# A change to a kernel

A Trainium2 kernel in Tile for eight cores. Each change is traced through the code before it is run; then its result is given, and at the end why.

## The inputs

From the reference program:

~~~python
D_MODEL = 1024
BATCH = 1
SEQ = 512
DEPTH = 2
D_MIX = D_MODEL
HEAD_DIM = 64
H_FOX = 6
FOX_W = H_FOX * HEAD_DIM
CONV_GROUPS = 4
CONV_W = CONV_GROUPS * HEAD_DIM
CONV_K = 3
H_MLA = 6
Q_LORA = 256
KV_LORA = 256
QK_NOPE = 64
QK_ROPE = 32
V_DIM = 64
MLA_W = H_MLA * V_DIM
N_OUT_HEADS = D_MIX // HEAD_DIM
IN_W = 3 * FOX_W + H_FOX + 3 * CONV_W + Q_LORA + KV_LORA + QK_ROPE
ROPE_THETA = 10000.0
Q_BLOCK = 128
D_FF = 2816
N_EXPERTS = 8
TOP_K = 2
D_EXPERT = 3584
MOE_BLOCK = 128
N_DENSE = (DEPTH + 1) // 2
N_MOE = DEPTH // 2
ALPHA = (2 * DEPTH) ** 0.25
BETA = (8 * DEPTH) ** -0.25
LN_EPS = 1e-5
RMS_EPS = 1e-6
kernel_name = 'hybrid_fox_conv_mla_deepnorm_moe'
_drawn_inputs = setup_float32
def setup_float32(seed: int = 0) -> dict:
    key = jax.random.key(0)
    ks = jax.random.split(key, 24)
    def nrm(k, shape, scale):
        return jax.random.normal(k, shape, jnp.float32) * scale
    return {
        'x': nrm(ks[0], (BATCH, SEQ, D_MODEL), 1.0),
        'c': nrm(ks[1], (BATCH, D_MODEL), 1.0),
        'w_mod': nrm(ks[2], (DEPTH, D_MODEL, 6 * D_MODEL), 0.3 * D_MODEL ** -0.5),
        'b_mod': nrm(ks[3], (DEPTH, 6 * D_MODEL), 0.02),
        'w_in': nrm(ks[4], (DEPTH, D_MODEL, IN_W), D_MODEL ** -0.5),
        'b_fgate': jnp.linspace(1.0, 5.0, H_FOX, dtype=jnp.float32)[None, :] + nrm(ks[5], (DEPTH, H_FOX), 0.1),
        'w_conv': nrm(ks[6], (DEPTH, CONV_K, CONV_W), CONV_K ** -0.5),
        'q_norm_g': 1.0 + nrm(ks[7], (DEPTH, Q_LORA), 0.02),
        'kv_norm_g': 1.0 + nrm(ks[8], (DEPTH, KV_LORA), 0.02),
        'w_uq': nrm(ks[9], (DEPTH, Q_LORA, H_MLA * (QK_NOPE + QK_ROPE)), Q_LORA ** -0.5),
        'w_ukv': nrm(ks[10], (DEPTH, KV_LORA, H_MLA * (QK_NOPE + V_DIM)), KV_LORA ** -0.5),
        'head_norm_g': 1.0 + nrm(ks[11], (DEPTH, D_MIX), 0.02),
        'w_o': nrm(ks[12], (DEPTH, D_MIX, D_MODEL), BETA * D_MIX ** -0.5),
        'ln1_g': 1.0 + nrm(ks[13], (DEPTH, D_MODEL), 0.02),
        'ln1_b': nrm(ks[14], (DEPTH, D_MODEL), 0.02),
        'ln2_g': 1.0 + nrm(ks[15], (DEPTH, D_MODEL), 0.02),
        'ln2_b': nrm(ks[16], (DEPTH, D_MODEL), 0.02),
        'ffn_w_gate': nrm(ks[17], (N_DENSE, D_MODEL, D_FF), D_MODEL ** -0.5),
        'ffn_w_up': nrm(ks[18], (N_DENSE, D_MODEL, D_FF), D_MODEL ** -0.5),
        'ffn_w_down': nrm(ks[19], (N_DENSE, D_FF, D_MODEL), BETA * D_FF ** -0.5),
        'router_w': nrm(ks[20], (N_MOE, D_MODEL, N_EXPERTS), D_MODEL ** -0.5),
        'exp_w_gate': nrm(ks[21], (N_MOE, N_EXPERTS, D_MODEL, D_EXPERT), D_MODEL ** -0.5),
        'exp_w_up': nrm(ks[22], (N_MOE, N_EXPERTS, D_MODEL, D_EXPERT), D_MODEL ** -0.5),
        'exp_w_down': nrm(ks[23], (N_MOE, N_EXPERTS, D_EXPERT, D_MODEL), BETA * D_EXPERT ** -0.5),
    }
def setup_float32(seed=0):
    import zlib
    import numpy as np
    out = dict(_drawn_inputs(seed))
    spreads = {}
    factors = {'q_norm_g': 8.0, 'kv_norm_g': 5.372, 'head_norm_g': 4.138}
    for name, (base, spread) in spreads.items():
        noise = np.random.default_rng([zlib.crc32(name.encode()), seed]).standard_normal(out[name].shape)
        drawn = base * np.exp(spread * noise) if base else spread * noise
        out[name] = jnp.asarray(drawn.astype(out[name].dtype))
    for name, factor in factors.items():
        out[name] = (out[name] * factor).astype(out[name].dtype)
    return out
def setup_inputs():
    return {k: jnp.asarray(v).astype(jnp.bfloat16) for k, v in setup_float32(0).items()}
~~~

## The kernel

This version passes the check below. Parts that the changes do not touch are left out, as marked.

~~~python
# ... lines 1 to 9 stand in the diff
ALPHA = 4.0 ** 0.25
GROUPS = [list(range(8))]
CORES = ("core_a", "core_b", "hbm")
def input_shard_spec():
    return {
        "x": (None, CORES, None),
        "w_mod": (None, None, CORES),
        "ffn_w_gate": (None, None, CORES),
        "ffn_w_up": (None, None, CORES),
        "ffn_w_down": (None, CORES, None),
        "exp_w_gate": (None, None, None, CORES),
        "exp_w_up": (None, None, None, CORES),
# ... lines 22 to 28 stand in the diff
    for p in range(3):
        for a in range(2):
            for j in range(3):
                base[32 * j + 2 * p + a, 256 + p * 128 + a * 64:256 + p * 128 + (a + 1) * 64] = 1.0
    mask = np.zeros((8, 128, 512), np.float32)
    for r in range(8):
        q = r * 64 + np.arange(64)
        m = np.where(np.arange(512)[None, :] <= q[:, None], 0.0, -1e30)
        mask[r, 0:64] = m
        mask[r, 64:128] = m
    inv = 10000.0 ** (-np.arange(0, 32, 2, dtype=np.float32) / np.float32(32))
    ang = np.arange(512, dtype=np.float32)[None, :] * inv[:, None].astype(np.float32)
    cos, sin = np.cos(ang), np.sin(ang)
    rope = np.zeros((8, 32, 2, 64), np.float32)
    for r in range(8):
        s = slice(r * 64, r * 64 + 64)
        rope[r, 0:16, 0] = cos[:, s]
# ... lines 46 to 82 stand in the diff
        for n, cnt in (("ln1_g", 16), ("ln1_b", 16), ("ln2_g", 16), ("ln2_b", 16), ("head_norm_g", 16),
                       ("q_norm_g", 4), ("kv_norm_g", 4)):
            nc.sync.dma_start(out=vecB[o:o + cnt, :], in_=ins[n].rearrange("l (k p) -> (l k) p", p=128))
            VB[n] = o
            o += cnt
        nc.sync.dma_start(out=vecB[o:o + 12, :], in_=ins["w_conv"].rearrange("l j (t p) -> (l j t) p", p=128))
# ... lines 89 to 98 stand in the diff
            w = {}
            w["in"] = wp.tile([128, 8, 2470], BF16, name="w_in", tag="w_in")
            src = ins["w_in"][l].rearrange("(k p) n -> p k n", p=128)
            for k in range(8):
                nc.sync.dma_start(out=w["in"][:, k, :], in_=src[:, k, :])
            w["uq"] = wp.tile([128, 2, 576], BF16, name="w_uq")
            nc.sync.dma_start(out=w["uq"][:], in_=ins["w_uq"][l].rearrange("(k p) n -> p k n", p=128))
            w["ukv"] = wp.tile([128, 2, 768], BF16, name="w_ukv")
            nc.sync.dma_start(out=w["ukv"][:], in_=ins["w_ukv"][l].rearrange("(k p) n -> p k n", p=128))
            w["o"] = wp.tile([128, 8, 1024], BF16, name="w_o", tag="w_o")
# ... lines 109 to 122 stand in the diff
        V.tensor_copy(idb[:], base[:, 0:128])
        blk = cp.tile([128, 128], BF16, name="blk")
# ... lines 125 to 130 stand in the diff
        V.memset(onesb[:], 1.0 / 1024)
        ones256 = cp.tile([128, 128], BF16, name="ones256")
        V.memset(ones256[:], 1.0 / 256)
        eps_ln = cp.tile([128, 1], F32, name="eps_ln")
        V.memset(eps_ln[:], 1e-5)
        eps_rms = cp.tile([128, 1], F32, name="eps_rms")
        V.memset(eps_rms[:], 1e-6)
        bfg32 = cp.tile([6, 2], F32, name="bfg32")
        V.tensor_copy(bfg32[:], bfg[:])
        pA = ps([128, 104], BF16)
        nc.tensor.transpose(pA[:], vecA[:], idb[0:104, 0:104])
        vA = cp.tile([128, 104], F32, name="vA")
        V.tensor_copy(vA[:], pA[:])
        pB = ps([128, 100], BF16)
# ... lines 145 to 152 left out
        xT = sp2.tile([128, 8, 64], F32, name="xT")
# ... lines 154 to 163 left out
        for l in range(2):
# ... lines 165 to 172 left out
            with tc.collective(replica_groups=GROUPS, shared_outs=[every[:]], sems=1) as cc:
                inc = cc.remote_dma_broadcast_einops(every[:], mine[:], remote_sem=cc.sems[0], repeat="R p f -> S p R f")
                cc.wait_inc(cc.sems[0], inc, acquire=[every[:]])
# ... lines 176 to 180 left out
        def chunk(l, c):
            return mods[l][:, c * 8:(c + 1) * 8]
        def bc(v, n=64):
            return v.unsqueeze(2).to_broadcast([v.shape[0], v.shape[1], n])
        def combine(g, b, scale, shift, name):
            A = cp.tile([128, 8], F32, name=name + "A")
            B = cp.tile([128, 8], F32, name=name + "B")
            V.tensor_tensor(A[:], g, scale, op=ALU.mult)
            V.tensor_tensor(B[:], b, scale, op=ALU.mult)
            V.tensor_tensor(B[:], B[:], shift, op=ALU.add)
            return A[:], B[:]
        def affine(n, A, B):
            h32 = sp.tile([128, 8, 64], F32, name="h32")
            V.tensor_tensor(h32[:], n, bc(A), op=ALU.mult)
            V.tensor_tensor(h32[:], h32[:], bc(B), op=ALU.add)
            hi = sp2.tile([128, 8, 64], F16, name="h_hi")
# ... lines 197 to 203 stand in the diff
            for k in range(8):
                mm(pm[:], lhsT=ones32[:], rhs=r[:, k, :], start=(k == 0), stop=(k == 7))
            mean = sp.tile([128, 64], F32, name="ln_mean")
            V.tensor_copy(mean[:], pm[:])
            V.tensor_tensor(r[:], r[:], mean[:].unsqueeze(1).to_broadcast([128, 8, 64]), op=ALU.subtract)
            sq = sp.tile([128, 8, 64], BF16, name="ln_sq")
            S.activation(sq[:], r[:], ACT.Square)
            pv = ps([128, 64])
            for k in range(8):
                mm(pv[:], lhsT=onesb[:], rhs=sq[:, k, :], start=(k == 0), stop=(k == 7))
            rstd = sp.tile([128, 64], F32, name="ln_rstd")
            S.activation(rstd[:], pv[:], ACT.Ln, bias=eps_ln[:])
            S.activation(rstd[:], rstd[:], ACT.Exp, scale=-0.5)
            V.tensor_tensor(r[:], r[:], rstd[:].unsqueeze(1).to_broadcast([128, 8, 64]), op=ALU.mult)
            return r
        def residual(n, g, b):
            x = sp2.tile([128, 8, 64], F32, name="xT")
# ... lines 221 to 223 left out
        def mixer(l, w, h32, hhi):
# ... lines 225 to 313 left out
            for src in (lhi, llo):
                for k in range(2):
                    mm(pVM[:], lhsT=src[:, 2 + k, :], rhs=ukv[:, k, :, 64:128], start=(i == 0), stop=(i == 3))
                    i += 1
            km = sp.tile([96, 6, 64], F16, name="km")
            V.tensor_copy(km[0:64], pKM[:])
            S.copy(vs[:, 384:768], pVM[:].rearrange("p h d -> p (h d)"))
            kr1 = sp.tile([96, 64], F32, name="kr1")
            kr2 = sp.tile([96, 64], F32, name="kr2")
            V.tensor_tensor(kr1[64:96], pR[64:96, :], rope[64:96, 0, :], op=ALU.mult)
            V.tensor_tensor(kr2[64:96], pR[96:128, :], rope[64:96, 1, :], op=ALU.mult)
            V.tensor_tensor(km[64:96], kr1[64:96].unsqueeze(1).to_broadcast([32, 6, 64]),
                            kr2[64:96].unsqueeze(1).to_broadcast([32, 6, 64]), op=ALU.add)
# ... lines 327 to 333 stand in the diff
                rs = cc.sems[0]
                for dst, src in ((lfa[:], lf[:]), (hla[:], halo[:]),
                                 (kfa[:].rearrange("p r a f -> p r (a f)"), kf[:].rearrange("p a f -> p (a f)")),
                                 (kma[:].rearrange("p r a f -> p r (a f)"), km[:].rearrange("p a f -> p (a f)")),
                                 (vsa[:], vs[:])):
                    tot += cc.remote_dma_broadcast_einops(dst, src, remote_sem=rs, repeat="R p f -> S p R f")
                cc.wait_inc(rs, tot, acquire=[kfa[:], kma[:], vsa[:], lfa[:], hla[:]])
            pQ = ps([128, 3, 64])
            for t in range(3):
                proj(pQ[:, t, :], t * 128, 128)
            qf = sp.tile([128, 3, 64], F16, name="qf")
            S.copy(qf[:], pQ[:])
            pQM = ps([128, 6, 64])
            for h in range(6):
                i = 0
                for src in (lhi, llo):
                    for k in range(2):
                        mm(pQM[:, h, :], lhsT=wq[:, k, h, :], rhs=src[:, k, :], start=(i == 0), stop=(i == 3))
                        i += 1
            qm = sp.tile([96, 6, 64], F16, name="qm")
            S.copy(qm[0:64], pQM[0:64])
            qr1 = sp.tile([96, 6, 64], F32, name="qr1")
            qr2 = sp.tile([96, 6, 64], F32, name="qr2")
            V.tensor_tensor(qr1[64:96], pQM[64:96], rope[64:96, 0, :].unsqueeze(1).to_broadcast([32, 6, 64]), op=ALU.mult)
# ... lines 358 to 368 stand in the diff
            V.tensor_tensor_scan(out=Fc[:], data0=mixer.ones6[:], data1=lfa[:].rearrange("p r f -> p (r f)"), initial=0.0,
                                 op0=ALU.mult, op1=ALU.add)
            G = sp.tile([6, 512], F32, name="G", tag="G")
            V.tensor_scalar(G[:], Fc[:], -8.0, None, op0=ALU.mult)
            V.tensor_copy(fst[0:6, :], G[:])
            V.tensor_tensor(G[:], G[:], fst[0:6, :], op=ALU.subtract)
            V.tensor_copy(fst[32:38, :], G[:])
            gm = sp.tile([6, 512], BF16, name="gm")
            V.tensor_copy(gm[:], G[:])
            V.tensor_tensor(fst[64:70, :], G[:], gm[:], op=ALU.subtract)
            oT = sp.tile([128, 8, 64], F32, name="oT")
            pOs = []
            for grp in range(2):
                pO = ps([128, 6, 64])
                pOs.append(pO)
                for p in range(3):
                    pS_ = ps([128, 8, 64])
                    for a in range(2):
                        o_ = pS_[a * 64:(a + 1) * 64]
                        if grp == 0:
                            mm(o_, lhsT=qf[a * 64:(a + 1) * 64, p, :], rhs=kfa[a * 64:(a + 1) * 64, :, p, :],
                               start=True, stop=False, skip_group_check=True)
                        else:
                            mm(o_, lhsT=qm[:, 2 * p + a, :], rhs=kma[:, :, 2 * p + a, :], start=True, stop=True)
# ... lines 393 to 399 stand in the diff
                    V.tensor_scalar(mx[:], mx[:], -sc, None, op0=ALU.mult)
                    pr = sp2.tile([128, 512], F16, name="pr")
                    S.activation(pr[:], sm[:], ACT.Exp, bias=mx[:], scale=sc)
                    pT = ps([64, 8, 128], F16)
                    for r in range(8):
                        nc.tensor.transpose(pT[:, r, :], pr[:, r * 64:(r + 1) * 64], id16[:])
                    pt = sp2.tile([64, 8, 128], F16, name="pt")
                    V.tensor_copy(pt[:], pT[:])
                    for a in range(2):
                        h = 2 * p + a
                        hv = grp * 384 + h * 64
                        for r in range(8):
                            mm(pO[0:64, h, :], lhsT=vsa[:, r, hv:hv + 64], rhs=pt[:, r, a * 64:(a + 1) * 64],
# ... lines 413 to 418 left out
                for a in range(2):
                    t0 = 0 if grp == 0 else 5
                    V.tensor_tensor(oT[a * 64:(a + 1) * 64, t0:t0 + 3, :],
                                    pO[0:64].rearrange("p (t a) f -> p a t f", a=2)[:, a],
                                    rd[:].rearrange("p (t a) f -> p a t f", a=2)[:, a], op=ALU.mult)
            V.tensor_copy(hz[:, 1:9, :], hla[:])
            V.tensor_copy(u[:, :, 0:2], hz[:, bass.ds(pid, 1), :].rearrange("p o (t j) -> p (o t) j", t=2))
            cw = vec("w_conv", l, 6)
            for t in range(2):
                cv = sp2.tile([128, 64], F32, name="cv")
                V.tensor_scalar(cv[:], u[:, t, 0:64], cw[:, t:t + 1], None, op0=ALU.mult)
                V.scalar_tensor_tensor(out=cv[:], in0=u[:, t, 1:65], scalar=cw[:, 2 + t:3 + t], in1=cv[:], op0=ALU.mult, op1=ALU.add)
                V.scalar_tensor_tensor(out=cv[:], in0=u[:, t, 2:66], scalar=cw[:, 4 + t:5 + t], in1=cv[:], op0=ALU.mult, op1=ALU.add)
                V.tensor_tensor(oT[:, 3 + t, :], cv[:], bg[:, t, :], op=ALU.mult)
            osq = sp.tile([128, 8, 64], BF16, name="osq")
# ... lines 434 to 440 stand in the diff
            on = sp.tile([128, 8, 64], F16, name="on")
            V.tensor_tensor(on[:], oT[:], ors[:], op=ALU.mult)
            pY = ps([128, 8, 64])
            for m in range(8):
                for t in range(8):
                    mm(pY[:, m, :], lhsT=w["o"][:, t, m * 128:(m + 1) * 128], rhs=on[:, t, :], start=(t == 0), stop=(t == 7))
            return pY
        hz = cp.tile([128, 9, 4], F32, name="hz")
        V.memset(hz[:], 0.0)
# ... lines 450 to 456 stand in the diff
            with tc.collective(replica_groups=GROUPS, shared_outs=outs_, sems=1) as cc:
                tot = cc.remote_dma_broadcast_einops(ha[:].rearrange("p r k f -> p r (k f)"), hhi[:].rearrange("p k f -> p (k f)"),
                                                     remote_sem=cc.sems[0], repeat="R p f -> S p R f")
                if extra is not None:
                    tot += cc.remote_dma_broadcast_einops(extra[0][:].rearrange("p r k f -> p r (k f)"),
                                                          extra[1][:].rearrange("p k f -> p (k f)"),
                                                          remote_sem=cc.sems[0], repeat="R p f -> S p R f")
                cc.wait_inc(cc.sems[0], tot, acquire=outs_)
            return ha
        def reduce_scatter(send):
            recv = ap.tile([128, 8, 512], F16, name="recv", tag="vsa")
            with tc.collective(replica_groups=GROUPS, shared_outs=[recv[:]], sems=1) as cc:
                inc = cc.remote_dma_broadcast_einops(recv[:], send[:], remote_sem=cc.sems[0], rearrange="R p S f -> S p R f")
                cc.wait_inc(cc.sems[0], inc, acquire=[recv[:]])
            pY = ps([128, 8, 64])
# ... lines 472 to 491 stand in the diff
        pY = mixer(0, W0, h32, hhi)
        n = layer_norm(pY[:], 0, chunk(0, 2), xT)
        A, B = combine(vec("ln1_g", 0, 8), vec("ln1_b", 0, 8), chunk(0, 4), chunk(0, 3), "c0")
# ... lines 495 to 509 stand in the diff
        A, B = combine(vec("ln2_g", 0, 8), vec("ln2_b", 0, 8), chunk(1, 1), chunk(1, 0), "c1")
        h32, hhi = affine(n[:], A, B)
        xT = residual(n, vec("ln2_g", 0, 8), vec("ln2_b", 0, 8))
        pY = mixer(1, W1, h32, hhi)
        n = layer_norm(pY[:], 1, chunk(1, 2), xT)
# ... lines 515 to 587 stand in the diff
        nc.sync.dma_start(out=outs[0][0].rearrange("(r p) d -> p r d", p=64), in_=xa[:])
~~~

## The check

Each version is built for the chip and then run in the instruction-level simulator with its race detector on. The run must end, and the outputs must be finite and agree with the reference within bounds. A version can fail by a data race, a semaphore race, a deadlock, NaN or inf, wrong values, a read of memory that it has not written, or a refusal by the build. The simulator fills memory that was never written with NaN and refuses most reads of bytes that still belong to an earlier tile. Tile gives a tile its slot at its first write; tiles of one tag take their slots in the order in which the code first writes them, while other ready work may be reordered; a deadlock over slots is found when the kernel is built. The race detector takes semaphore waits and drains, with what follows from them, as order. Queue order serves between TensorE's matmuls and transposes, except in the row-tile case below; on another engine it does not order a compute instruction's write after an earlier compute instruction's read, whatever the distance. It also counts as data races, when nothing orders them, two engines on one PSUM bank and 32-partition quadrant, reads included; two matmuls from different row tiles of one tiling mode into one bank and quadrant; and two Pool instructions in which different Q7 cores both read or both write the same 16 partitions, the cores being counted from each operand's start partition. A wait on an engine's compute instruction covers its earlier compute instructions. Most reads of SBUF or PSUM bytes last written under another tensor's name are refused, padding included.

## Change 1, to the kernel above

~~~diff
--- before.py
+++ after.py
@@ -1,9 +1,12 @@
 import numpy as np
 from concourse import mybir
+from concourse.dve_ops import TENSOR_MUL_SAT
 import concourse.bass as bass
 F32 = mybir.dt.float32
 F16 = mybir.dt.float16
 BF16 = mybir.dt.bfloat16
+I32 = mybir.dt.int32
+U32 = mybir.dt.uint32
 ACT = mybir.ActivationFunctionType
 ALU = mybir.AluOpType
 AX = mybir.AxisListType
@@ -22,7 +25,11 @@
         "exp_w_down": (None, None, CORES, None),
     }
 def _tables():
-    base = np.zeros((128, 640), np.float32)
+    base = np.zeros((128, 1232), np.float32)
+    base[0:64, 640:704] = np.triu(np.ones((64, 64)), 1)
+    base[:, 704:712] = np.arange(8)
+    base[0:64, 712:720] = np.arange(64)[:, None] + 64 * np.arange(8)[None, :]
+    base[:, 720:1232] = np.arange(512)
     base[:, 0:128] = np.eye(128)
     base[0:64, 128:192] = 1.0 / 64
     base[64:128, 192:256] = 1.0 / 64
@@ -46,37 +53,43 @@
         rope[r, 16:32, 0] = cos[:, s]
         rope[r, 0:16, 1] = sin[:, s]
         rope[r, 16:32, 1] = sin[:, s]
-    return base, mask.astype(np.float32), rope.astype(np.float32)
+    sio = np.zeros((8, 64, 128), np.float32) + 128 * np.arange(8)[:, None, None] + np.arange(128)
+    return base, mask.astype(np.float32), rope.astype(np.float32), sio.astype(np.float32)
 def kernel(tc, ins, outs):
     nc = tc.nc
     pid = nc.partition_id()
-    base_np, mask_np, rope_np = _tables()
+    base_np, mask_np, rope_np, sio_np = _tables()
     t_base = nc.inline_tensor(base_np, name="tbase")
     t_mask = nc.inline_tensor(mask_np, name="tmask")
     t_rope = nc.inline_tensor(rope_np, name="trope")
+    t_sio = nc.inline_tensor(sio_np, name="tsio")
     from contextlib import ExitStack
     with ExitStack() as st:
         cp = st.enter_context(tc.sbuf_pool(name="const", bufs=1))
-        wp = st.enter_context(tc.sbuf_pool(name="wts", bufs=1))
-        ap = st.enter_context(tc.sbuf_pool(name="act", bufs=1))
-        sp = st.enter_context(tc.sbuf_pool(name="small", bufs=1))
-        sp2 = st.enter_context(tc.sbuf_pool(name="small2", bufs=2))
+        eb = st.enter_context(tc.sbuf_pool(name="eb", bufs=2))
         pp = st.enter_context(tc.psum_pool(name="ps", bufs=8))
+        st1 = ExitStack()
+        wp = st1.enter_context(tc.sbuf_pool(name="wts", bufs=1))
+        ap = st1.enter_context(tc.sbuf_pool(name="act", bufs=1))
+        sp = st1.enter_context(tc.sbuf_pool(name="small", bufs=1))
+        sp2 = st1.enter_context(tc.sbuf_pool(name="small2", bufs=2))
+        def big():
+            return eb.tile([128, 11264], BF16, name="eb", tag="eb")
         def ps(shape, dt=F32):
             return pp.tile(shape, dt, tag="ps", name="ps")
         mm = nc.tensor.matmul
         V = nc.vector
         S = nc.scalar
         nc.scalar.preload_act_table_set("natural_log_exp_and_others")
-        x_tok = ap.tile([64, 1024], BF16, name="x_tok")
+        x_tok = ap.tile([64, 1024], BF16, name="x_tok", tag="xtok")
         nc.sync.dma_start(out=x_tok[:], in_=ins["x"][0])
         vecA = cp.tile([104, 128], BF16, name="vecA")
         nc.sync.dma_start(out=vecA[96:104, :], in_=ins["c"][0].rearrange("(k p) -> k p", p=128))
         nc.sync.dma_start(out=vecA[0:96, :], in_=ins["b_mod"].rearrange("l (g p) -> (l g) p", p=128))
-        base = cp.tile([128, 640], F32, name="base")
+        base = cp.tile([128, 1232], F32, name="base")
         nc.sync.dma_start(out=base[:], in_=t_base[:, :])
-        wm = [wp.tile([128, 8, 768], BF16, name="wmod0", tag="wmod")]
-        nc.sync.dma_start(out=wm[0][:], in_=ins["w_mod"][0].rearrange("(k p) n -> p k n", p=128))
+        wm = [big()[:, 0:6144].rearrange("p (k n) -> p k n", k=8)]
+        nc.sync.dma_start(out=wm[0], in_=ins["w_mod"][0].rearrange("(k p) n -> p k n", p=128))
         vecB = cp.tile([100, 128], BF16, name="vecB")
         o = 0
         VB = {}
@@ -89,10 +102,12 @@
         VB["w_conv"] = o
         bfg = cp.tile([6, 2], BF16, name="bfg")
         nc.sync.dma_start(out=bfg[:], in_=ins["b_fgate"].rearrange("l h -> h l"))
-        mask = cp.tile([128, 512], F32, name="mask")
+        mask = ap.tile([128, 512], F32, name="mask")
         nc.sync.dma_start(out=mask[:], in_=t_mask[bass.ds(pid, 1), :, :].rearrange("o p f -> (o p) f"))
         rope = cp.tile([96, 2, 64], F32, name="rope")
         nc.sync.dma_start(out=rope[64:96], in_=t_rope[bass.ds(pid, 1)].rearrange("o p a f -> (o p) a f"))
+        siota = cp.tile([64, 128], F32, name="siota")
+        nc.sync.dma_start(out=siota[:], in_=t_sio[bass.ds(pid, 1)].rearrange("o p f -> (o p) f"))
         rtr = cp.tile([128, 8, 8], BF16, name="rtr")
         nc.sync.dma_start(out=rtr[:], in_=ins["router_w"][0].rearrange("(k p) e -> p k e", p=128))
         def load_mixer_weights(l):
@@ -109,14 +124,27 @@
             nc.sync.dma_start(out=w["o"][:], in_=ins["w_o"][l].rearrange("(k p) n -> p k n", p=128))
             return w
         W0 = load_mixer_weights(0)
-        wm.append(wp.tile([128, 8, 768], BF16, name="wmod1", tag="wmod"))
-        nc.sync.dma_start(out=wm[1][:], in_=ins["w_mod"][1].rearrange("(k p) n -> p k n", p=128))
-        wfg = wp.tile([128, 8, 352], BF16, name="wfg", tag="wfg")
-        nc.sync.dma_start(out=wfg[:], in_=ins["ffn_w_gate"][0].rearrange("(k p) n -> p k n", p=128))
-        wfu = wp.tile([128, 8, 352], BF16, name="wfu", tag="wfu")
-        nc.sync.dma_start(out=wfu[:], in_=ins["ffn_w_up"][0].rearrange("(k p) n -> p k n", p=128))
-        wfd = wp.tile([88, 4, 1024], BF16, name="wfd", tag="wfd")
-        nc.sync.dma_start(out=wfd[:], in_=ins["ffn_w_down"][0].rearrange("(j p) n -> p j n", p=88))
+        wm.append(big()[:, 0:6144].rearrange("p (k n) -> p k n", k=8))
+        nc.sync.dma_start(out=wm[1], in_=ins["w_mod"][1].rearrange("(k p) n -> p k n", p=128))
+        ffn = big()
+        wfg = ffn[:, 0:2816].rearrange("p (k n) -> p k n", k=8)
+        wfu = ffn[:, 2816:5632].rearrange("p (k n) -> p k n", k=8)
+        wfd = ffn[:, 5632:8704].rearrange("p (j n) -> p j n", j=3)
+        nc.sync.dma_start(out=wfg, in_=ins["ffn_w_gate"][0].rearrange("(k p) n -> p k n", p=128))
+        nc.sync.dma_start(out=wfu, in_=ins["ffn_w_up"][0].rearrange("(k p) n -> p k n", p=128))
+        nc.sync.dma_start(out=wfd[:, 0:2], in_=ins["ffn_w_down"][0][0:256].rearrange("(j p) n -> p j n", p=128))
+        nc.sync.dma_start(out=wfd[0:96, 2], in_=ins["ffn_w_down"][0][256:352])
+        def load_expert(e, t):
+            wgu = t[:, 0:7168].rearrange("p (k n) -> p k n", k=8)
+            wd = t[:, 7168:11264].rearrange("p (j n) -> p j n", j=4)
+            nc.sync.dma_start(out=wgu[:, :, 0:448], in_=ins["exp_w_gate"][0, e].rearrange("(k p) n -> p k n", p=128))
+            up = ins["exp_w_up"][0, e].rearrange("(k p) n -> p k n", p=128)
+            nc.sync.dma_start(out=wgu[:, :, 512:896], in_=up[:, :, 0:384])
+            nc.sync.dma_start(out=wgu[:, :, 448:512], in_=up[:, :, 384:448])
+            nc.sync.dma_start(out=wd[:, 0:3], in_=ins["exp_w_down"][0, e, 0:384].rearrange("(j p) n -> p j n", p=128))
+            nc.gpsimd.memset(wd[64:128, 3], 0.0)
+            nc.sync.dma_start(out=wd[0:64, 3], in_=ins["exp_w_down"][0, e, 384:448])
+            return wgu, wd
         id16 = cp.tile([128, 128], F16, name="id16")
         V.tensor_copy(id16[:], base[:, 0:128])
         idb = cp.tile([128, 128], BF16, name="idb")
@@ -125,6 +153,15 @@
         V.tensor_copy(blk[:], base[:, 128:256])
         sel = cp.tile([96, 3, 128], BF16, name="sel")
         V.tensor_copy(sel[:], base[0:96, 256:640].rearrange("p (a b) -> p a b", a=3))
+        tri = cp.tile([64, 64], BF16, name="tri")
+        V.tensor_copy(tri[:], base[0:64, 640:704])
+        one1 = cp.tile([64, 64], BF16, name="one1")
+        V.memset(one1[:], 1.0)
+        ones8 = cp.tile([64, 8], F32, name="ones8")
+        V.memset(ones8[:], 1.0)
+        iota8 = base[0:64, 704:712]
+        tokid = base[0:64, 712:720]
+        tiota = base[:, 720:1232]
         ones32 = cp.tile([128, 128], F32, name="ones32")
         V.memset(ones32[:], 1.0 / 1024)
         onesb = cp.tile([128, 128], BF16, name="onesb")
@@ -197,7 +234,7 @@
             V.tensor_copy(hi[:], h32[:])
             return h32, hi
         def layer_norm(y, l, gate, xT):
-            r = sp.tile([128, 8, 64], F32, name="ln_r")
+            r = sp.tile([128, 8, 64], F32, name="ln_r", tag="Fc")
             V.tensor_tensor(r[:], y, bc(gate), op=ALU.mult)
             V.scalar_tensor_tensor(out=r[:], in0=xT[:], scalar=ALPHA, in1=r[:], op0=ALU.mult, op1=ALU.add)
             pm = ps([128, 64])
@@ -327,7 +364,7 @@
             kfa = ap.tile([128, 8, 3, 64], F16, name="kfa")
             kma = ap.tile([96, 8, 6, 64], F16, name="kma")
             vsa = ap.tile([64, 8, 768], F16, name="vsa", tag="vsa")
-            lfa = ap.tile([6, 8, 64], F32, name="lfa")
+            lfa = ap.tile([6, 8, 64], F32, name="lfa", tag="xtok")
             hla = ap.tile([128, 8, 4], F32, name="hla")
             with tc.collective(replica_groups=GROUPS, shared_outs=[kfa[:], kma[:], vsa[:], lfa[:], hla[:]], sems=1) as cc:
                 tot = 0
@@ -358,11 +395,11 @@
             V.tensor_tensor(qr2[64:96], pQM[96:128], rope[64:96, 1, :].unsqueeze(1).to_broadcast([32, 6, 64]), op=ALU.mult)
             V.tensor_tensor(qm[64:96], qr1[64:96], qr2[64:96], op=ALU.add)
             Fc = sp.tile([6, 512], F32, name="Fc", tag="Fc")
-            ones6 = cp.tile([6, 512], F32, name="ones6")
+            ones6 = ap.tile([6, 512], F32, name="ones6")
             if l == 0:
                 V.memset(ones6[:], 1.0)
                 mixer.ones6 = ones6
-                fst = cp.tile([96, 512], BF16, name="fst")
+                fst = ap.tile([96, 512], BF16, name="fst")
                 V.memset(fst[:], 0.0)
                 mixer.fst = fst
             fst = mixer.fst
@@ -393,7 +430,7 @@
                     if grp == 0:
                         mm(pS_[:], lhsT=sel[:, p, :], rhs=fst[:], start=False, stop=True, skip_group_check=True)
                     sc = 0.125 if grp == 0 else 96.0 ** -0.5
-                    sm = sp2.tile([128, 512], F32, name="sm")
+                    sm = sp2.tile([128, 512], F32, name="sm", tag="sm")
                     V.tensor_tensor(sm[:], pS_[:].rearrange("p r f -> p (r f)"), mask[:], op=ALU.add)
                     mx = sp2.tile([128, 1], F32, name="mx")
                     V.reduce_max(mx[:], sm[:], axis=AX.X)
@@ -434,7 +471,7 @@
             S.activation(osq[:], oT[:], ACT.Square)
             pN = ps([128, 8, 64])
             mm(pN[:], lhsT=blk[:], rhs=osq[:], start=True, stop=True)
-            ors = sp.tile([128, 8, 64], F32, name="ors")
+            ors = sp.tile([128, 8, 64], F32, name="ors", tag="G")
             S.activation(ors[:], pN[:], ACT.Ln, bias=eps_rms[:])
             S.activation(ors[:], ors[:], ACT.Exp, scale=-0.5)
             V.tensor_tensor(ors[:], ors[:], bc(vec("head_norm_g", l, 8)), op=ALU.mult)
@@ -450,7 +487,7 @@
         ones16 = cp.tile([128, 64], F16, name="ones16")
         V.memset(ones16[:], 1.0)
         def exchange_h(hhi, extra=None):
-            ha = ap.tile([128, 8, 8, 64], F16, name="ha")
+            ha = ap.tile([128, 8, 8, 64], F16, name="ha", tag="vsa")
             outs_ = [ha[:]]
             if extra is not None:
                 outs_.append(extra[0][:])
@@ -472,20 +509,18 @@
             for r in range(8):
                 mm(pY[:], lhsT=id16[:], rhs=recv[:, r, :], start=(r == 0), stop=(r == 7))
             return pY
-        def gate_up(wg, wu, ha, n, width, wts=None):
-            t = sp.tile([128, 4, 512], F16, name="t_ff")
-            for j in range(n):
+        def ffn_hidden(wg, wu, ha):
+            t = sp.tile([128, 3, 512], F16, name="t_ff")
+            for j, width in enumerate((128, 128, 96)):
                 pg = ps([128, 8, 64])
                 pu = ps([128, 8, 64])
+                c0 = j * 128
                 for k in range(8):
-                    mm(pg[0:width], lhsT=wg[:, k, j * width:(j + 1) * width], rhs=ha[:, :, k, :], start=(k == 0), stop=(k == 7))
+                    mm(pg[0:width], lhsT=wg[:, k, c0:c0 + width], rhs=ha[:, :, k, :], start=(k == 0), stop=(k == 7))
                 for k in range(8):
-                    mm(pu[0:width], lhsT=wu[:, k, j * width:(j + 1) * width], rhs=ha[:, :, k, :], start=(k == 0), stop=(k == 7))
-                sg = sp2.tile([128, 512], F32, name="sg")
+                    mm(pu[0:width], lhsT=wu[:, k, c0:c0 + width], rhs=ha[:, :, k, :], start=(k == 0), stop=(k == 7))
+                sg = sp2.tile([128, 512], F32, name="sg", tag="sm")
                 S.activation(sg[0:width], pg[0:width].rearrange("p r f -> p (r f)"), ACT.Silu)
-                if wts is not None:
-                    V.tensor_tensor(sg[0:width].rearrange("p (r f) -> p r f", r=8), sg[0:width].rearrange("p (r f) -> p r f", r=8),
-                                    wts[0:width], op=ALU.mult)
                 V.tensor_tensor(t[0:width, j, :], sg[0:width], pu[0:width].rearrange("p r f -> p (r f)"), op=ALU.mult)
             return t
         h32, hhi = affine(xT[:], chunk(0, 1), chunk(0, 0))
@@ -495,15 +530,16 @@
         h32, hhi = affine(n[:], A, B)
         xT = residual(n, vec("ln1_g", 0, 8), vec("ln1_b", 0, 8))
         W1 = load_mixer_weights(1)
+        EW = [load_expert(e, big()) for e in range(2)]
         nc.scalar.preload_act_table_set("silu_and_others")
         ha = exchange_h(hhi)
-        t = gate_up(wfg, wfu, ha, 4, 88)
+        t = ffn_hidden(wfg, wfu, ha)
         nc.scalar.preload_act_table_set("natural_log_exp_and_others")
-        send = wp.tile([128, 8, 8, 64], F16, name="send", tag="wmod")
+        send = ap.tile([128, 8, 8, 64], F16, name="send")
         for m in range(8):
             pd = ps([128, 8, 64])
-            for j in range(4):
-                mm(pd[:], lhsT=wfd[:, j, m * 128:(m + 1) * 128], rhs=t[0:88, j, :], start=(j == 0), stop=(j == 3))
+            for j, width in enumerate((128, 128, 96)):
+                mm(pd[:], lhsT=wfd[0:width, j, m * 128:(m + 1) * 128], rhs=t[0:width, j, :], start=(j == 0), stop=(j == 2))
             (V.tensor_copy if m % 2 else S.copy)(send[:, :, m, :], pd[:])
         pY = reduce_scatter(send[:].rearrange("p s m f -> p s (m f)"))
         n = layer_norm(pY[:], 0, chunk(0, 5), xT)
@@ -515,73 +551,194 @@
         A, B = combine(vec("ln1_g", 1, 8), vec("ln1_b", 1, 8), chunk(1, 4), chunk(1, 3), "c2")
         h32, hhi = affine(n[:], A, B)
         xT = residual(n, vec("ln1_g", 1, 8), vec("ln1_b", 1, 8))
+        xT1 = cp.tile([128, 8, 64], F32, name="xT1")
+        nc.gpsimd.tensor_copy(xT1[:], xT[:])
+        pay = cp.tile([64, 4], F32, name="pay")
+        htok = cp.tile([64, 1024], BF16, name="htok")
         pl = ps([64, 8])
         for k in range(8):
             mm(pl[:], lhsT=hhi[:, k, :], rhs=rtr[:, k, :], start=(k == 0), stop=(k == 7))
+        pT = ps([64, 8, 128], F16)
+        for k in range(8):
+            nc.tensor.transpose(pT[:, k, :], hhi[:, k, :], id16[:])
         lg = sp.tile([64, 8], F32, name="lg")
         V.tensor_copy(lg[:], pl[:])
         m8 = sp.tile([64, 8], F32, name="m8")
         V.max(out=m8[:], in_=lg[:])
-        w1 = sp.tile([64, 4], F32, name="w1")
+        mi = sp.tile([64, 8], U32, name="mi")
+        V.max_index(out=mi[:], in_max=m8[:], in_values=lg[:])
+        w1 = sp.tile([64, 2], F32, name="w1")
         V.tensor_tensor(w1[:, 0:1], m8[:, 1:2], m8[:, 0:1], op=ALU.subtract)
         S.activation(w1[:, 1:2], w1[:, 0:1], ACT.Exp)
-        V.tensor_scalar(w1[:, 2:3], w1[:, 1:2], 1.0, None, op0=ALU.add)
-        V.reciprocal(w1[:, 2:3], w1[:, 2:3])
-        V.tensor_tensor(w1[:, 3:4], w1[:, 1:2], w1[:, 2:3], op=ALU.mult)
-        wa = sp.tile([64, 8], F32, name="wa")
-        V.tensor_scalar(wa[:], lg[:], m8[:, 0:1], w1[:, 2:3], op0=ALU.is_equal, op1=ALU.mult)
-        wb = sp.tile([64, 8], F32, name="wb")
-        V.tensor_scalar(wb[:], lg[:], m8[:, 1:2], w1[:, 3:4], op0=ALU.is_equal, op1=ALU.mult)
-        V.tensor_tensor(wa[:], wa[:], wb[:], op=ALU.add)
-        wrep = sp.tile([64, 8, 128], F16, name="wrep", tag="G")
-        V.tensor_copy(wrep[:], wa[:].unsqueeze(2).to_broadcast([64, 8, 128]))
-        pw = ps([128, 8, 64])
+        S.copy(htok[:], pT[:].rearrange("p k f -> p (k f)"))
+        V.tensor_copy(pay[:, 0:2], mi[:, 0:2])
+        V.tensor_scalar(pay[:, 2:3], w1[:, 1:2], 1.0, None, op0=ALU.add)
+        V.reciprocal(pay[:, 2:3], pay[:, 2:3])
+        V.tensor_tensor(pay[:, 3:4], w1[:, 1:2], pay[:, 2:3], op=ALU.mult)
+        st1.close()
+        mp = st.enter_context(tc.sbuf_pool(name="moe", bufs=1))
+        sp = st.enter_context(tc.sbuf_pool(name="small3", bufs=1))
+        sp2 = st.enter_context(tc.sbuf_pool(name="small4", bufs=2))
+        EW += [load_expert(e, mp.tile([128, 11264], BF16, name=f"eb{e}")) for e in (2, 3)]
+        pall = sp.tile([64, 8, 4], F32, name="pall")
+        hall = mp.tile([64, 8, 1024], BF16, name="hall", tag="send")
+        nc.scalar.preload_act_table_set("silu_and_others")
+        with tc.collective(replica_groups=GROUPS, shared_outs=[pall[:], hall[:]], sems=2) as cc:
+            i0 = cc.remote_dma_broadcast_einops(pall[:], pay[:], remote_sem=cc.sems[0], repeat="R p f -> S p R f")
+            i1 = cc.remote_dma_broadcast_einops(hall[:], htok[:], remote_sem=cc.sems[1], repeat="R p f -> S p R f")
+            cc.wait_inc(cc.sems[0], i0, acquire=[pall[:]])
+            cc.wait_inc(cc.sems[1], i1, acquire=[hall[:]])
+        mk = sp.tile([64, 2, 8, 8], F32, name="mk")
+        for c in range(2):
+            V.tensor_tensor(mk[:, c], iota8.unsqueeze(1).to_broadcast([64, 8, 8]),
+                            pall[:, :, c:c + 1].to_broadcast([64, 8, 8]), op=ALU.is_equal)
+        mall = sp.tile([64, 8, 8], BF16, name="mall")
+        V.tensor_tensor(mall[:], mk[:, 0], mk[:, 1], op=ALU.add)
+        pP = ps([64, 8, 8])
+        mm(pP[:], lhsT=tri[:], rhs=mall[:], start=True, stop=False, skip_group_check=True)
+        for R in range(7):
+            mm(pP[:, R + 1:8, :], lhsT=one1[0:64, 0:64], rhs=mall[:, R, :].unsqueeze(1).to_broadcast([64, 7 - R, 8]),
+               start=False, stop=(R == 6), skip_group_check=True)
+        pC = ps([64, 8])
+        for R in range(8):
+            mm(pC[:], lhsT=one1[0:64, 0:64], rhs=mall[:, R, :], start=(R == 0), stop=(R == 7))
+        tot = sp.tile([64, 3, 8], F32, name="tot")
+        V.tensor_copy(tot[:, 0], pC[:])
+        V.tensor_tensor_scan(out=tot[:, 1], data0=ones8[:], data1=tot[:, 0], initial=0.0, op0=ALU.mult, op1=ALU.add)
+        V.tensor_tensor(tot[:, 1], tot[:, 1], tot[:, 0], op=ALU.subtract)
+        V.tensor_scalar(tot[:, 2], tot[:, 0], 1.0, None, op0=ALU.max)
+        cnt = sp.tile([1, 2, 8], I32, name="cnt")
+        V.tensor_copy(cnt[:], tot[0:1, 1:3])
+        pos = sp.tile([64, 8, 8], F32, name="pos")
+        V.tensor_tensor(pos[:], pP[:], tot[:, 1].unsqueeze(1).to_broadcast([64, 8, 8]), op=ALU.add)
+        sl = sp.tile([64, 2, 8], F32, name="sl")
+        for c in range(2):
+            V.tensor_tensor(mk[:, c], mk[:, c], pos[:], op=ALU.mult)
+        V.tensor_reduce(sl[:], mk[:], axis=AX.X, op=ALU.add)
+        oh1 = sp.tile([64, 8, 128], BF16, name="oh1", tag="oh1")
+        oh = sp.tile([64, 8, 128], BF16, name="oh", tag="oh")
+        for R in range(8):
+            V.tensor_scalar(oh1[:, R, :], siota[:], sl[:, 0, R:R + 1], None, op0=ALU.is_equal)
+            V.scalar_tensor_tensor(out=oh[:, R, :], in0=siota[:], scalar=sl[:, 1, R:R + 1], in1=oh1[:, R, :],
+                                   op0=ALU.is_equal, op1=ALU.add)
+        xb = sp.tile([128, 8, 128], BF16, name="xb", tag="xb")
+        for half in range(2):
+            px = ps([128, 4, 128])
+            for kk in range(4):
+                k = half * 4 + kk
+                for R in range(8):
+                    mm(px[:, kk, :], lhsT=hall[:, R, k * 128:(k + 1) * 128], rhs=oh[:, R, :], start=(R == 0), stop=(R == 7))
+            (S.copy if half else V.tensor_copy)(xb[:, half * 4:half * 4 + 4, :], px[:])
+        wtk = sp.tile([64, 8, 4], F16, name="wtk")
+        nc.gpsimd.memset(wtk[:], 0.0)
+        nc.gpsimd.tensor_copy(wtk[:, :, 0], tokid)
+        nc.gpsimd.tensor_copy(wtk[:, :, 1], pall[:, :, 3])
+        nc.gpsimd.tensor_tensor(wtk[:, :, 3], pall[:, :, 2], pall[:, :, 3], op=ALU.subtract)
+        pI = ps([128, 2])
+        for R in range(8):
+            mm(pI[:], lhsT=oh[:, R, :], rhs=wtk[:, R, 0:2], start=(R == 0), stop=False)
+        for R in range(8):
+            mm(pI[:], lhsT=oh1[:, R, :], rhs=wtk[:, R, 2:4], start=False, stop=(R == 7))
+        sinf = sp.tile([128, 2], F32, name="sinf")
+        V.tensor_copy(sinf[:], pI[:])
+        xs = mp.tile([128, 8, 1536], BF16, name="xs", tag="xs")
+        sall = sp.tile([128, 8, 2], F32, name="sall")
+        nc.gpsimd.memset(xs[:, :, 1024:1536], 0.0)
+        with tc.collective(replica_groups=GROUPS, shared_outs=[xs[:], sall[:]], sems=1) as cc:
+            inc = 0
+            for k in range(8):
+                inc += cc.remote_dma_broadcast_einops(xs[:, k, 0:1024].rearrange("p (R s) -> p R s", R=8), xb[:, k, :],
+                                                      remote_sem=cc.sems[0], repeat="R p s -> S p R s")
+            inc += cc.remote_dma_broadcast_einops(sall[:], sinf[:], remote_sem=cc.sems[0], repeat="R p s -> S p R s")
+            cc.wait_inc(cc.sems[0], inc, acquire=[xs[:], sall[:]])
+        wsc = mp.tile([128, 8, 512], F16, name="wsc")
+        for b in range(8):
+            nc.gpsimd.tensor_scalar(wsc[:, b, :], tiota, sall[:, b, 0:1], sall[:, b, 1:2], op0=ALU.is_equal, op1=ALU.mult)
+        def width(eng, e, i):
+            r = eng.value_load(cnt[0:1, 1, e:e + 1], min_val=1, max_val=512)
+            h = eng.shape_register(i)
+            eng.move_shape([h], [[(1, r)]])
+            return h
+        ye = mp.tile([128, 8, 512], F16, name="ye")
+        nc.gpsimd.memset(ye[:], 0.0)
+        tex = [mp.tile([128, 4, 512], BF16, name=f"t_ex{i}") for i in range(2)]
+        for i in range(2):
+            nc.gpsimd.memset(tex[i][64:128, 3, :], 0.0)
+        npe = [width(nc.tensor, e, e) for e in range(8)]
+        send = mp.tile([128, 8, 1536], F16, name="send", tag="send")
         for e in range(8):
-            mm(pw[:, e, :], lhsT=wrep[:, e, :], rhs=id16[0:64, 0:64], start=True, stop=True)
-        wmine = sp.tile([128, 8, 64], F16, name="wmine")
-        V.tensor_copy(wmine[:], pw[:])
-        wall = ap.tile([128, 8, 8, 64], F16, name="wall", tag="vsa")
-        nc.scalar.preload_act_table_set("silu_and_others")
-        ha = exchange_h(hhi, extra=(wall, wmine))
-        yacc = wp.tile([128, 8, 512], F32, name="yacc", tag="w_o")
-        for e in range(8):
-            if e % 2 == 0:
-                ex = wp.tile([128, 11264], BF16, name="ex", tag="w_in")
-                wg = ex[:, 0:3584].rearrange("p (k n) -> p k n", k=8)
-                wu = ex[:, 3584:7168].rearrange("p (k n) -> p k n", k=8)
-                wd = ex[0:112, 7168:11264].rearrange("p (j n) -> p j n", j=4)
-            else:
-                wg = wp.tile([128, 8, 448], BF16, name="wg", tag="wfg")[:]
-                wu = wp.tile([128, 8, 448], BF16, name="wu", tag="wfu")[:]
-                wd = wp.tile([112, 4, 1024], BF16, name="wd", tag="wfd")[:]
-            nc.sync.dma_start(out=wg, in_=ins["exp_w_gate"][0, e].rearrange("(k p) n -> p k n", p=128))
-            nc.sync.dma_start(out=wu, in_=ins["exp_w_up"][0, e].rearrange("(k p) n -> p k n", p=128))
-            nc.sync.dma_start(out=wd, in_=ins["exp_w_down"][0, e].rearrange("(j p) n -> p j n", p=112))
-            t = gate_up(wg, wu, ha, 4, 112, wts=wall[:, :, e, :])
+            if e >= 4:
+                EW.append(load_expert(e, big()))
+            wgu, wd = EW[e]
+            n_p = npe[e]
+            n_a = width(nc.scalar, e, e % 2)
+            n_v = width(nc.vector, e, e % 2)
+            base_v = nc.vector.value_load(cnt[0:1, 0, e:e + 1], min_val=0, max_val=1024)
+            xe = sp2.tile([128, 8, 512], BF16, name="xe")
+            V.tensor_copy(xe[:], xs[:, :, bass.ds(base_v, 512)])
+            t = tex[e % 2]
+            for j in range(4):
+                if j < 3:
+                    pg, pu = ps([128, 512]), ps([128, 512])
+                    for p_, c0 in ((pg, j * 128), (pu, 512 + j * 128)):
+                        for k in range(8):
+                            mm(p_[:].shape_from_register(n_p), lhsT=wgu[:, k, c0:c0 + 128],
+                               rhs=xe[:, k, :].shape_from_register(n_p), start=(k == 0), stop=(k == 7))
+                    g_, u_, w_ = pg[:], pu[:], 128
+                else:
+                    pg = ps([128, 512])
+                    for k in range(8):
+                        mm(pg[:].shape_from_register(n_p),
+                           lhsT=wgu[:, k, 384:512],
+                           rhs=xe[:, k, :].shape_from_register(n_p), start=(k == 0), stop=(k == 7))
+                    g_, u_, w_ = pg[0:64], pg[64:128], 64
+                sg = sp2.tile([128, 512], F16, name="sg")
+                S.activation(sg[0:w_].shape_from_register(n_a), g_.shape_from_register(n_a), ACT.Silu)
+                V.custom_op(TENSOR_MUL_SAT, out=t[0:w_, j, :].shape_from_register(n_v), in0=sg[0:w_].shape_from_register(n_v),
+                            in1=u_.shape_from_register(n_v), s0=3.0e38, s1=-3.0e38)
             for m in range(8):
-                pd = ps([128, 8, 64])
+                pd = ps([128, 512])
                 for j in range(4):
-                    mm(pd[:], lhsT=wd[:, j, m * 128:(m + 1) * 128], rhs=t[0:112, j, :], start=(j == 0), stop=(j == 3))
-                if e == 0:
-                    V.tensor_copy(yacc[:, m, :], pd[:].rearrange("p r f -> p (r f)"))
+                    mm(pd[:].shape_from_register(n_p), lhsT=wd[:, j, m * 128:(m + 1) * 128],
+                       rhs=t[:, j, :].shape_from_register(n_p), start=(j == 0), stop=(j == 3))
+                if m % 2:
+                    S.activation(ye[:, m, :].shape_from_register(n_a), pd[:].shape_from_register(n_a), ACT.Copy)
                 else:
-                    V.tensor_tensor(yacc[:, m, :], yacc[:, m, :], pd[:].rearrange("p r f -> p (r f)"), op=ALU.add)
+                    V.tensor_copy(ye[:, m, :].shape_from_register(n_v), pd[:].shape_from_register(n_v))
+            V.tensor_copy(send[:, :, bass.ds(base_v, 512)], ye[:])
         nc.scalar.preload_act_table_set("natural_log_exp_and_others")
-        send = wp.tile([128, 8, 8, 64], F16, name="send", tag="wmod")
-        for m in range(8):
-            V.tensor_copy(send[:, :, m, :], yacc[:, m, :].rearrange("p (r f) -> p r f", r=8))
-        pY = reduce_scatter(send[:].rearrange("p s m f -> p s (m f)"))
-        n = layer_norm(pY[:], 1, chunk(1, 5), xT)
-        xo = sp.tile([128, 8, 64], F32, name="xo", tag="Fc")
+        yr = mp.tile([128, 8, 1024], F16, name="yr", tag="xs")
+        with tc.collective(replica_groups=GROUPS, shared_outs=[yr[:]], sems=1) as cc:
+            inc = cc.remote_dma_broadcast_einops(yr[:], send[:, :, 0:1024], remote_sem=cc.sems[0], rearrange="R p S f -> S p R f")
+            cc.wait_inc(cc.sems[0], inc, acquire=[yr[:]])
+        ys = sp.tile([128, 8, 128], F16, name="ys", tag="xb")
+        for half in range(2):
+            pq = ps([128, 4, 128])
+            for b in range(4):
+                for r in range(8):
+                    c0 = (half * 4 + b) * 128
+                    mm(pq[:, b, :], lhsT=yr[:, r, c0:c0 + 128], rhs=id16[:], start=(r == 0), stop=(r == 7))
+            (S.copy if half else V.tensor_copy)(ys[:, half * 4:half * 4 + 4, :], pq[:])
+        po = ps([128, 512])
+        for b in range(8):
+            mm(po[:], lhsT=ys[:, b, :], rhs=wsc[:, b, :], start=(b == 0), stop=(b == 7))
+        yo = sp.tile([128, 8, 64], F16, name="yo")
+        V.tensor_copy(yo[:], po[:].rearrange("p (r f) -> p r f", r=8))
+        yT = sp.tile([128, 8, 64], F16, name="yT")
+        with tc.collective(replica_groups=GROUPS, shared_outs=[yT[:]], sems=1) as cc:
+            inc = cc.remote_dma_broadcast_einops(yT[:], yo[:], remote_sem=cc.sems[0], rearrange="R p S f -> S p R f")
+            cc.wait_inc(cc.sems[0], inc, acquire=[yT[:]])
+        n = layer_norm(yT[:], 1, chunk(1, 5), xT1)
+        xo = sp.tile([128, 8, 64], F32, name="xo", tag="oh1")
         V.tensor_tensor(xo[:], n[:], bc(vec("ln2_g", 1, 8)), op=ALU.mult)
         xb = sp.tile([128, 8, 64], BF16, name="xb")
         V.tensor_tensor(xb[:], xo[:], bc(vec("ln2_b", 1, 8)), op=ALU.add)
         pT = ps([64, 8, 128], BF16)
         for k in range(8):
             nc.tensor.transpose(pT[:, k, :], xb[:, k, :], idb[:])
-        xs = sp.tile([64, 1024], BF16, name="xs")
+        xs = sp.tile([64, 1024], BF16, name="xsend", tag="oh")
         V.tensor_copy(xs[:], pT[:].rearrange("p k f -> p (k f)"))
-        xa = wp.tile([64, 8, 1024], BF16, name="xa", tag="w_in")
+        xa = mp.tile([64, 8, 1024], BF16, name="xa", tag="xs")
         with tc.collective(replica_groups=GROUPS, shared_outs=[xa[:]], sems=1) as cc:
             inc = cc.remote_dma_broadcast_einops(xa[:], xs[:], remote_sem=cc.sems[0], repeat="R p f -> S p R f")
             cc.wait_inc(cc.sems[0], inc, acquire=[xa[:]])
~~~

### Trace

1. Hunks in order.
- Imports and `_tables`: `base` widens to 1232 columns (triangle, expert iota, token ids, 0..511); `sio` is a per-core slot iota.
- Pools: `eb` (bufs=2) holds w_mod, ffn and expert weights; `st1` wraps wts, act, small and small2.
- `x_tok`/`lfa` share `xtok`; `mask`, `ones6`, `fst` move to `ap`.
- `ffn` splits 352 as 128+128+96; `load_expert` is new.
- `ln_r` takes `Fc`, `ors` takes `G`, `ha` takes `vsa`, `sg` takes `sm`.
- The dense MoE becomes a sorted dispatch: `pay`, `htok`, `pall`, `hall`, `oh`, `xs`, shape registers, `send` with 1536 columns, and five collectives after `st1.close()`.

2. Do the two `eb` slots deadlock? First writes come in the order wm0 (slot 0), wm1 (1), ffn (0, after wm0), e0 (1, after wm1), e1 (0, after ffn), e4 and on. The DMAs of e1 stand before `ffn_hidden(wfg, wfu, ha)`, which reads ffn. They wait on that release, and nothing `ffn_hidden` needs waits on e1: `ha`, `t` and `send` are in other tags. Other ready work may pass the held load. The old `wmod` tag with one slot also wrote wmod1 ahead of reads of wmod0. No cycle appears.

3. Retagged slots. `Fc`: Fc(l=0), r, r, Fc(l=1), r. Each r is last read by `affine` and `residual`, ahead of the next first write. `G`: its last reader is `fst[64:70, :]`, ahead of `ors`. `vsa`: vsa, ha, recv, vsa, ha never occurs beyond layer 0's `ha`; `ffn_hidden` finishes with `ha` before `recv` is needed, and `recv` is in `shared_outs`. At l=1 the `ap.tile` for `ones6` is never written, so it takes no slot.

4. Dense FFN: widths 128, 128, 96 cover 352. `wfd[:, 0:2]` loads rows 0..255 and `wfd[0:96, 2]` rows 256..351; the matmul reads `wfd[0:width, j]` and `t[0:width, j]`, so unwritten rows 96..127 stay unread.

5. Is anything of `st1` read after it closes? `hhi`, `lg`, `m8`, `mi` and `w1` are last used in lines ahead of `st1.close()`. `xT` is copied to `xT1` in `cp`. `layer_norm` looks up `sp` when called, so it takes the new pool. Nothing stale is read.

6. Space in stage two, bytes per partition. eb 45056. mp: eb2 and eb3 45056, send 24576, xs 24576, wsc 8192, ye 8192, tex 8192 = 118784. small3 about 13160 (oh1, oh, xb, Fc 2048 each, ln_sq, yo, yT 1024 each, the rest small). small4: xe 16384 and sg 2048 = 18432. Sum 195432. Printed `cp` tiles: base 4928, xT1 2048, htok 2048 and about 6000 of others, near 15300. The total is near 210700 against about 212992 (208 KiB). The `cp` tiles of the omitted lines decide the remainder, so this stays an open risk and not a finding.

7. Routing. `mk[:, c]` marks expert c-choice; `mall` adds both. `tri` with k<m counts earlier tokens in a block; the R loop adds block R to blocks R+1..7 (R=0 shape [64,7,8], R=6 shape [64,1,8]), all after one `start=True` over the whole output. `tot[:, 1]` is an exclusive sum. Hence slots are unique in 0..1023, exact in fp32. `cnt[:, 0]` holds the base, `cnt[:, 1]` the count, at least 1.

8. Weights. `wtk` columns are token id, w2, 0, w1-w2. `oh` gives (id, w2) for either choice and `oh1` adds (0, w1-w2), so first choices get w1. Ids up to 511 are exact in fp16. Column 2 is read, and `memset(wtk)` wrote it. The Pool writes all start at partition 0, so the same cores own the same rows.

9. `xs`: core R fills slots 128R..128R+127, which agrees with `siota`. `bass.ds(base_v, 512)` reaches at most 1024+512=1536, the tile's width; columns 1024..1535 are zeroed. The sum of `inc` covers eight k sends and `sall`.

10. Experts. `wgu[:, k, 384:512]` is gate 384..447 then up 384..447, as loaded. For j=3, `g_ = pg[0:64]`, `u_ = pg[64:128]`. ACT and Vector read different quadrants and `sg` orders them. `custom_op` has a single PSUM input and one SBUF input, so the two-SBUF-quadrant hazard does not arise; the Trainium skill's PSUM page limits a Vector instruction to one PSUM tensor input, which is kept. Rows 64..127 of `t[:, 3]` and `wd[:, 3]` are zeroed.

11. Are unwritten columns read? `mm` on n_p writes count columns, and ACT and Vector read the same count through n_a and n_v from `cnt[0:1, 1, e]`. `ye` is zeroed first, so its tail is finite. Narrow writes all land in SBUF, and PSUM outputs stay fp32 except the transpose.

12. `send`: e=0 writes 0..511; e=3 writes from its base; e=7 writes through base+511. A stale tail past an expert's count is overwritten by a later expert, whose base is where that count ends. Counts sum to 1024 and none exceeds 512, so 0..1023 is fully and correctly written. An empty expert's tail is overwritten likewise, or lies past 1023.

13. Could a Vector or Scalar shape register be rewritten early? `e % 2` reuses register 0 at e=2. The move and its users sit on one engine in program order; whether the scheduler keeps register dependencies is not shown. No printed line breaks it.

14. Return path. `yr[:, R]` is the partial sum of d-chunk S. `pq` sums r through `id16`, each b group ending before the next starts in its bank. `po` contracts slots with `wsc`, whose block b comes from core b. `yo` is split by token block and `yT[:, R]` is d-chunk R, the layout that `layer_norm` expects. `yr` takes `xs`'s slot after the last `xe` copy; `xa` follows after `pq`.

15. PSUM: in the order of the code at most six `ps` tiles are live together, out of 8. The two-semaphore collective waits on each semaphore for its own increment. Routing logits are computed as before; `htok` rounds h to bf16, a small added error.

16. Weighing: no certain fault was found. The open risks are the space total, the register handling and the bf16 tokens. The riskiest new access is the overlapping `send[:, :, bass.ds(base_v, 512)]`, closed by ascending bases and the copy order over e. The forecast is a pass, with a build refusal over space the likeliest alternative.

Verdict before the run: it passes the check (chance of passing: 73 in 100).

### Result

The version passed the check.

## Why change 1 passed

A near version read memory that it had not written, or went out of bounds:

~~~text
concourse.bass_interp.WorkerFailure: Worker process crashed during simulation: 1 (exit code 1), 2 (exit code 1), 3 (exit code 1), 4 (exit code 1), 5 (exit code 1), 6 (exit code 1), 7 (exit code 1), 8 (exit code 1)
Worker 1 raised RuntimeError: Attempt to read data for sbuf tensor ye_2788 (id: 259) accessed memory that's potentially conflicting with
- ye_2627 (line 697, id: 253)
(The other workers' errors are in this exception's `raised`, and on stderr.)
~~~

From that version to this one:

~~~diff
--- before.py
+++ after.py
@@ -660,4 +660,6 @@
             eng.move_shape([h], [[(1, r)]])
             return h
+        ye = mp.tile([128, 8, 512], F16, name="ye")
+        nc.gpsimd.memset(ye[:], 0.0)
         tex = [mp.tile([128, 4, 512], BF16, name=f"t_ex{i}") for i in range(2)]
         for i in range(2):
@@ -695,7 +697,4 @@
                 V.custom_op(TENSOR_MUL_SAT, out=t[0:w_, j, :].shape_from_register(n_v), in0=sg[0:w_].shape_from_register(n_v),
                             in1=u_.shape_from_register(n_v), s0=3.0e38, s1=-3.0e38)
-            ye = sp.tile([128, 8, 512], F16, name="ye")
-            if e < 1:
-                nc.gpsimd.memset(ye[:], 0.0)
             for m in range(8):
                 pd = ps([128, 512])
~~~

The easiest place to break is `V.tensor_copy(send[:, :, bass.ds(base_v, 512)], ye[:])`. It reads all 512 columns of `ye`, while the copies through `n_a` and `n_v` write only the expert's count. The columns past the count need an earlier write under the same tile.

The lines that keep this right are `ye = mp.tile([128, 8, 512], F16, name="ye")` and `nc.gpsimd.memset(ye[:], 0.0)`, both before the expert loop. One tile serves all eight experts, so past a later expert's count lie zeros or an earlier expert's finite values, under one name.

The near version made `ye` inside the loop from `sp` (bufs=1) and ran the memset only under `if e < 1:`. Each later trip got a new tile on the same bytes with an unwritten tail. Its message reports a read of `ye_2788` that conflicts with `ye_2627`, made on line 697, which is the `ye = sp.tile` line in the loop. So both are tiles of that line from two trips, likely the second and the first. The only reader of `ye` is the copy into `send`. The deciding rule comes from the check: most reads of bytes last written under another tensor's name are refused.

The copied tails do no harm. Bases ascend, so each later copy replaces an earlier tail. The last base is at least 512, so all of `send[:, :, 0:1024]` is written, and expert 7's tail starts at 1024. A chip run was not run.

The trace in hindsight. The forecast was right. Step 11 decided it with "`ye` is zeroed first, so its tail is finite", and step 12 showed that the tails do not survive in columns 0..1023 of `send`. Step 11 did not name the other half: the tile is made once, outside the loop.

Step 12 has one false clause: "A stale tail past an expert's count is overwritten by a later expert". Expert 7 has no later expert; its tail starts at slot 1024, and only 0..1023 is sent.

The stage-two total of 195432 bytes recounts. Step 6's figure for the printed `cp` tiles does not: its own parts, 4928, 2048, 2048 and about 6000, add to about 15000 and not 15300, so its total would be near 210450, still under the limit. Step 6 leaned on left-out `cp` tiles, and step 13 left the reuse of registers by `e % 2` open. The pass settles that the kernel fits, that the registers serve in the simulator, and that the bf16 tokens stay within bounds.

To carry over. When a loop writes a tile through a runtime width and reads it whole, check that one tile, fully written beforehand, lives across all trips, or that a tile made anew on each trip is fully written on each trip. A memset on the first trip does not cover a tile made anew on each trip.
